# A change to a kernel

A Trainium2 kernel in raw Bass. Each change is traced through the code before it is run; then its result is given, and at the end why.

## The inputs

From the reference program:

~~~python
D_MODEL = 1024
BATCH = 1
SEQ = 2048
DEPTH = 2
DEC_BATCH = 8
DEC_SEQ = 16
PAST_LEN = 256
CHUNK = 64
N_A_LAYERS = DEPTH // 2
N_B_LAYERS = DEPTH - N_A_LAYERS
CONV_WIDTH = 3
D_CONV = D_MODEL
N_HEADS = 16
HEAD_DIM = 64
D_ATTN = N_HEADS * HEAD_DIM
Q_BLOCK = 128
EPS = 1e-6
kernel_name = "yoco_shortconv_stickbreaking_step"
_drawn_inputs = setup_inputs
def setup_inputs(seed: int = 0) -> dict:
    key = jax.random.key(seed)
    ks = jax.random.split(key, 20)
    f32 = jnp.float32
    nrm = lambda k, shape, s: jax.random.normal(k, shape, f32) * s
    return {
        "x_prompt": nrm(ks[0], (BATCH, SEQ, D_MODEL), 1.0),
        "x_sample": nrm(ks[1], (DEC_BATCH, DEC_SEQ, D_MODEL), 1.0),
        "state_conv": nrm(ks[2], (N_A_LAYERS, DEC_BATCH, CONV_WIDTH - 1, D_CONV), 1.0),
        "cache_k": nrm(ks[3], (DEC_BATCH, PAST_LEN, N_HEADS, HEAD_DIM), 1.0),
        "cache_v": nrm(ks[4], (DEC_BATCH, PAST_LEN, N_HEADS, HEAD_DIM), 1.0),
        "a_norm_pre": 1.0 + nrm(ks[5], (N_A_LAYERS, D_MODEL), 0.02),
        "a_w_in": nrm(ks[6], (N_A_LAYERS, D_MODEL, 4 * D_CONV), D_MODEL ** -0.5),
        "a_conv_w": nrm(ks[7], (N_A_LAYERS, CONV_WIDTH, D_CONV), CONV_WIDTH ** -0.5),
        "a_w_out": nrm(ks[8], (N_A_LAYERS, D_CONV, D_MODEL), D_CONV ** -0.5),
        "a_norm_post": 1.0 + nrm(ks[9], (N_A_LAYERS, D_MODEL), 0.02),
        "kv_norm": 1.0 + nrm(ks[10], (D_MODEL,), 0.02),
        "w_k": nrm(ks[11], (D_MODEL, D_ATTN), D_MODEL ** -0.5),
        "w_v": nrm(ks[12], (D_MODEL, D_ATTN), D_MODEL ** -0.5),
        "b_norm_pre": 1.0 + nrm(ks[13], (N_B_LAYERS, D_MODEL), 0.02),
        "b_w_in": nrm(ks[14], (N_B_LAYERS, D_MODEL, 2 * D_ATTN), D_MODEL ** -0.5),
        "b_w_out": nrm(ks[15], (N_B_LAYERS, D_ATTN, D_MODEL), D_ATTN ** -0.5),
        "b_norm_post": 1.0 + nrm(ks[16], (N_B_LAYERS, D_MODEL), 0.02),
    }
def setup_inputs(seed=0):
    import zlib
    import numpy as np
    out = dict(_drawn_inputs(seed))
    spreads = {}
    factors = {'a_norm_post': 3.278, 'kv_norm': 2.886, 'b_norm_pre': 4.149, 'b_norm_post': 4.945}
    for name, (base, spread) in spreads.items():
        noise = np.random.default_rng([zlib.crc32(name.encode()), seed]).standard_normal(out[name].shape)
        drawn = base * np.exp(spread * noise) if base else spread * noise
        out[name] = __import__('jax').numpy.asarray(drawn.astype(out[name].dtype))
    for name, factor in factors.items():
        out[name] = (out[name] * factor).astype(out[name].dtype)
    return out
~~~

## The kernel

This version passes the check below. Parts that the changes do not touch are left out, as marked.

~~~python
import concourse.bass as bass
from concourse import mybir
from contextlib import ExitStack
import itertools
import numpy as np
F32 = mybir.dt.float32
F32R = mybir.dt.float32r
ALU = mybir.AluOpType
ACT = mybir.ActivationFunctionType
P = 128
D = 1024
KT = D // P
SEQ = 2048
NB, NQ = 8, 16
T = SEQ + NB * NQ
NT = T // P
PAST = 256
H, HD = 16, 64
SCALE = HD ** -0.5
EPS = 1e-6
CW = 3
GROUPS = [(0, 512), (512, 512), (1024, 384), (1408, 384), (1792, 384)]
NG = len(GROUPS)
QT = SEQ // P
QG = 4
NGQ = QT // QG
MASKED = -1e30
def nothing(*_):
    pass
def token_tiles(eng, first, second, third=nothing, slots=2):
    def step(j, k):
        at = lambda k: (j + k // slots, k % slots)
# ... lines 33 to 50 left out
def apart(eng, passed):
    eng.sem_inc(passed, 1)
# ... lines 53 to 55 left out
def make_tools(nc, ctx):
    def sb(name, shape, dt=F32):
        return ctx.enter_context(nc.sbuf_tensor(name, shape, dt))
    def pb(name, shape):
        return ctx.enter_context(nc.psum_tensor(name, shape, F32))
    sems = []
    def sem(name):
        sems.append(nc.alloc_semaphore(name))
        return sems[-1]
    def give_back():
        nc.clear_and_free_semaphores(sems)
        nc.all_engine_barrier()
    ctx.callback(give_back)
# ... lines 69 to 75 stand in the diff
        x_in = sb("n_x", [P, S, D])
        xs = sb("n_xs", [P, S, D])
        junk = sb("n_junk", [P, D])
        ss = sb("n_ss", [P, S])
# ... lines 80 to 85 left out
        eps_set, ident_loaded, consts_loaded = sem("n_eps_set"), sem("n_ident_loaded"), sem("n_consts_loaded")
        raw_loaded, gain_loaded, next_loaded = sem2("n_raw_loaded"), sem("n_gain_loaded"), sem("n_next_loaded")
        hi_ready, scaled, split = sem("n_w_hi"), sem("n_w_scaled"), sem("n_w_split")
        projected, passed, warm = sem("n_projected"), sem("n_passed"), sem("n_warm")
        HK = KT // 2
        raw, _, _, (gain, _) = room
        block = ctx.enter_context(nc.Block())
        @block.sync
        def _(sp):
            def load(j, s):
                sp.wait_ge(xs_ready[s], j)
                if is_sample(j, s, S):
                    src = x_sample
                else:
                    src = x_prompt[bass.ds((S * j + s) * P, P), :]
                sp.dma_start(x_in[:, s, :], src).then_inc(x_loaded[s], 16)
            for t in range(S):
                load(0, t)
                if t == 0:
                    sp.dma_start(ident[:, :], ident_in).then_inc(ident_loaded, 16)
            for m in range(2):
                sp.dma_start(raw[:, m, :, :], order[m][0](0)).then_inc(raw_loaded[m], 16)
# ... lines 108 to 111 left out
            for dst, src in consts:
                sp.dma_start(dst, src, allow_slow_non_contiguous=True).then_inc(consts_loaded, 16)
            sp.wait_ge(consts_loaded, 16 * len(consts))
        @block.gpsimd
        def _(pool):
            load_gains(pool, [gain], [gain_in], gain_loaded)
            pool.wait_ge(gain_loaded, 16)
            for s in range(2):
# ... lines 120 to 123 left out
                pool.dma_start(raw[:, s, :, :], order[2 + s][0](0)).then_inc(next_loaded, 16)
            pool.wait_ge(next_loaded, 32)
        @block.scalar
        def _(act):
            act.wait_ge(eps_set, 1)
            act.activation(std[:, 0:1], epsb[:, :], ACT.Sqrt).then_inc(warm, 1)
            act.wait_ge(warm, 1)
            def sums(j, s):
# ... lines 132 to 136 left out
                act.activation(std[:, s:s + 1], ss[:, s:s + 1], ACT.Sqrt, scale=1.0 / D,
                               bias=epsb[:, :]).then_inc(std_ready[s], 1)
            def high(j, s):
                t = S * j + s
                for h in range(2):
                    act.wait_ge(turned[h], t + 1 + S * h)
                    act.activation(xh[:, h * HK:(h + 1) * HK, bass.ds(t * P, P)], ps[:, h, :, :],
                                   ACT.Copy).then_inc(hi_done[h], 1)
            token_tiles(act, sums, high, slots=S)
        @block.vector
        def _(dve):
            dve.memset(epsb[:, :], EPS).then_inc(eps_set, 1)
            def scale(j, s):
# ... lines 150 to 153 left out
                dve.tensor_scalar(xs[:, s, :], x_in[:, s, :], rstd[:, s:s + 1], None,
                                  ALU.mult).then_inc(xs_ready[s], 1)
            def low(j, s):
                t = S * j + s
                at = bass.ds(t * P, P)
                for h in range(2):
                    half = slice(h * HK, (h + 1) * HK)
                    dve.wait_ge(hi_done[h], t + 1)
# ... lines 162 to 170 stand in the diff
            pe.wait_ge(ident_loaded, 16)
            def project_group(g, kt0, kt1):
                a, n = GROUPS[g]
                if kt0 == 0:
# ... lines 175 to 177 left out
                mm = project(pe, pg[g][:, 0:n], room[1][0], room[2][0], xh, xl, a, n, kt0, kt1)
                if kt1 == KT:
                    mm.then_inc(projected, 1)
            for t in range(NT):
                j, s = divmod(t, S)
                pe.wait_ge(xs_ready[s], j + 1)
                for h in range(2):
                    wait_past(pe, lo_done[h], t)
                    for i in range(HK):
                        kt = h * HK + i
                        mm = pe.transpose(ps[:, h, i, :], xs[:, s, kt * P:(kt + 1) * P], ident[:, :])
                    mm.then_inc(turned[h], 1)
# ... lines 190 to 195 left out
def stream_room(nc, ctx, tag, n_gains):
    new = lambda name, shape, dt=F32: ctx.enter_context(nc.sbuf_tensor(tag + name, shape, dt))
# ... lines 198 to 205 left out
    for tile, src in zip(gains, sources):
# ... lines 207 to 255 left out
def project(pe, out, w_h, w_l, x_h, x_l, a, n, kt0=0, kt1=KT):
    for kt in range(kt0, kt1):
# ... lines 258 to 260 left out
        mm = pe.matmul(out, w_l[:, kt, :], x_h[:, kt, r], start=False, stop=(kt == KT - 1))
    return mm
def phase_conv(nc, order, room, pg, st_rows, cw_all, ident, xh, xl, y_t, y_stored, e_stored, conv_p, conv_s):
    with ExitStack() as ctx:
        sb, pb, sem, sem2 = make_tools(nc, ctx)
# ... lines 266 to 278 left out
        passed = sem("c_passed")
# ... lines 280 to 301 left out
        def _(pe):
            for c in range(KT):
                mm = pe.transpose(pm[:, 0, c * 16:(c + 1) * 16], st_rows[:, c * P:(c + 1) * P],
# ... lines 305 to 307 left out
            def projections(c, first_m):
                for m in range(first_m, 4):
                    s = m % 2
                    pe.wait_ge(w_ready[s], 2 * c + m // 2 + 1)
                    for g, (a, n) in enumerate(GROUPS):
                        pe.wait_ge(evac[(m - 1) % 4], NG * c + g + 1)
                        mm = project(pe, pg[g][:, 0:n], wh[s], wl[s], xh, xl, a, n)
# ... lines 315 to 319 left out
            for c in range(KT):
                mm = pe.transpose(pm[0:18, c // 4, (c % 4) * P:(c % 4 + 1) * P], edge[:, c, :], ident[:, :])
# ... lines 322 to 389 left out
def out_weights(nc, ctx, tag):
    wh = ctx.enter_context(nc.sbuf_tensor(tag + "wh", [P, KT, D], F32R))
    at = (nc.sbuf_base + 31) // 32 * 32
# ... lines 393 to 399 left out
X_PARTS = [(0, 2 * i, 2 * i + 2) for i in range(FIRST_PARTS)] + [(1, 0, KT // 2), (1, KT // 2, KT)]
X_PARTS += [(g, 0, KT) for g in range(2, NG)]
def split_high(act, x32, xh, x_hi, first, end):
    for g, k0, k1 in X_PARTS[first:end]:
        a, n = GROUPS[g]
        act.activation(xh[:, k0:k1, a:a + n], x32[:, k0:k1, a:a + n], ACT.Copy).then_inc(x_hi, 1)
def split_low(dve, x32, xh, xl, x_hi, x_lo, first, end):
    for i in range(first, end):
        g, k0, k1 = X_PARTS[i]
# ... lines 409 to 412 left out
def phase_out(nc, tag, y_t, y_stored, e_stored, w_out, post_gain, x_prompt, x_sample, ident, epsb, out_prompt, out_sample,
              x32, xh, xl, x_hi, x_lo, stored, begin_next):
    with ExitStack() as ctx:
        sb, pb, sem, sem2 = make_tools(nc, ctx)
# ... lines 417 to 431 left out
        consts, passed = sem(tag + "consts"), sem(tag + "passed")
# ... lines 433 to 440 left out
        def _(sp):
            def load_y(j, s):
                sp.dma_start(y_in[:, s, :, :], y_view[:, :, bass.ds((2 * j + s) * P, P)]).then_inc(y_loaded[s], 16)
            def load(j, s):
# ... lines 445 to 448 left out
                src = x_sample if is_sample(j, s) else x_prompt[bass.ds((2 * j + s) * P, P), :]
# ... lines 450 to 461 left out
        def _(pool):
            def store(j, s):
                pool.wait_ge(summed[s], j + 1)
                apart(pool, passed)
                dst = out_sample if is_sample(j, s) else out_prompt[bass.ds((2 * j + s) * P, P), :]
# ... lines 467 to 579 left out
VW = 512
NVH = D // VW
# ... lines 582 to 585 left out
        sb, pb, sem, sem2 = make_tools(nc, ctx)
        sb("v_x_room", [P, KT * T])
        room = whole_room(sb, "v_", room)
        raw, wh, wl, (gain_kv, gain_b) = room
        hi = sb("v_hi", [P, 2, 512], F32R)
        lo = sb("v_lo", [P, 512], F32R)
# ... lines 592 to 594 left out
        vh = at_top("v_vh", [P, KT, VW], F32R, 0)
        vl, v_raw = (at_top("v_" + n, [P, KT, VW], dt, KT * VW * 4) for n, dt in (("vl", F32R), ("v_raw", F32)))
        pg = [pb(f"v_pg{g}", [P, 512]) for g in range(NG)]
# ... lines 598 to 600 left out
        passed, passed_sp = sem("v_passed"), sem("v_passed_sp")
# ... lines 602 to 605 left out
        v_loaded, v_hi, v_ready = sem2("v_v_loaded", KT), sem("v_v_hi"), sem("v_v_ready")
# ... lines 607 to 609 left out
        NV = NVH * NT
# ... lines 611 to 839 left out
Z_W = 512
ORDER = list(reversed(range(NGQ)))
UNITS = [(g, kp) for g in ORDER for kp in reversed(range(g + 1))]
# ... lines 843 to 846 left out
LEAD = 3800
PE_AT, ACT_AT, DVE_AT, POOL_AT, SP_AT = 0, 0, 600, 900, 1000
ZS, TS, US, KS, PS, AS, LAG = 2, 3, 4, 4, 8, 4, 2
# ... lines 850 to 854 left out
TOP_SIZE, EARLY_SIZE = 16 * SEQ, 8 * SEQ + 4 * (SEQ - FIRST_Q)
# ... lines 856 to 873 left out
PIECE_AT = run_up(piece_width(n) for n in range(N_PIECE))
# ... lines 875 to 903 left out
    for at, gx, m, part in chunks(pr):
# ... lines 905 to 916 left out
        self.top = top
        self.q, self.kh, self.kl = (at_top("a_" + n, [P, SEQ], F32R, at)
                                    for n, at in (("q0", Q_AT), ("kh0", KH_AT), ("kl0", KL_AT)))
# ... lines 920 to 924 left out
        for dst, top, bottom in self.sources:
# ... lines 926 to 937 left out
        _, top, bottom = self.sources[0]
        for part, src in ((slice(0, HD), top), (slice(HD, P), bottom)):
            sp.dma_start(self.q[part, 0:FIRST_Q].bitcast(F32), src[0:HD, 0:FIRST_Q]).then_inc(loaded, 16)
def phase_attend(nc, x_d, qz_v, w_room, qh_t, ql_t, kh_t, kl_t, sz_t, v_prompt, ident, oa_t, ob_t,
                 late, at_top, early, o_stored, ahead):
    with ExitStack() as ctx:
        sb, pb, sem, sem2 = make_tools(nc, ctx)
# ... lines 945 to 952 left out
        v_in = sb("a_v_in", [P, 2, QT, HD])
        a = sb("a_a", [P, US, QG, Z_W])
        keep = sb("a_keep", [P, KS, Z_W + 1])
        prod = sb("a_prod", [P, PS, Z_W + 2])
        ath = sb("a_ath", [P, AS, QG * P], F32R)
        atl = sb("a_atl", [P, AS, QG * P], F32R)
# ... lines 959 to 965 left out
        restart = pb("a_restart", [P, Z_W])
        assert nc.sbuf_base <= early.top - (TOP_SIZE - EARLY_SIZE)
        passed, passed_sp, q_rest = sem("a_passed"), sem("a_passed_sp"), sem("a_q_rest")
        qk_loaded, v_loaded = sem2("a_qk_loaded"), sem2("a_v_loaded")
        v_hi, v_ready = sem2("a_v_hi"), sem2("a_v_ready")
        z_ready, z_used, scanned, weighted = (sem("a_" + n) for n in ("z_ready", "z_used", "scanned", "weighted"))
        t_ready, at_hi, at_split, av_done = (sem("a_" + n) for n in ("t_ready", "at_hi", "at_split", "av_done"))
        ends_set, restart_set, o_read = sem("a_ends_set"), sem("a_restart_set"), sem("a_o_read")
# ... lines 974 to 1112 left out
        def _(pe):
# ... lines 1114 to 1131 left out
            def multiply(pr, hh, b):
                u, j = BLOCKS[b]
                c0, kb = block_from(b), QG * UNITS[u][1] + j
# ... lines 1135 to 1143 left out
            def value(pr, hh, b):
# ... lines 1145 to 1152 left out
                for q in range(block_from(b) // P, QG):
                    mm = pe.transpose(pt[:, turn_slot(hh, b), q * P:(q + 1) * P],
# ... lines 1155 to 1159 left out
            def chunk(pr, gx, m, part):
# ... lines 1161 to 1170 left out
                for k in range(PART_KT):
# ... lines 1172 to 1175 left out
                    mm = pe.matmul(pq[:, 0:n], wl[m][:, kt, :], x_h, start=False, stop=(kt == KT - 1))
# ... lines 1177 to 1191 left out
        def _(act):
            act.sem_inc(z_used, ZS)
            def score(pr, hh, n):
# ... lines 1195 to 1201 left out
                act.activation(keep[:, n % KS, 0:w], pz[:, n % ZS, 0:w], ACT.Sigmoid,
                               scale=-SCALE).then_inc(z_used, 1)
# ... lines 1204 to 1286 left out
        def _(pool):
# ... lines 1288 to 1296 left out
            def split_v(pr, hh):
                pool.wait_ge(v_loaded[hh], 16 * (pr + 1))
                apart(pool, passed)
                pool.tensor_copy(v2[hh][:, :, 0, :], v_in[:, hh, :, :]).then_inc(v_hi[hh], 1)
                pool.wait_ge(v_hi[hh], pr + 1)
                pool.tensor_tensor(v2[hh][:, :, 1, :], v_in[:, hh, :, :], v2[hh][:, :, 0, :].bitcast(F32),
                                   ALU.subtract).then_inc(v_ready[hh], 1)
# ... lines 1304 to 1335 left out
class Ahead:
# ... lines 1337 to 1350 left out
    def load_keys(self, sp, b):
        for kb in range(PAST // P):
            sp.dma_start(self.k_in[:, kb, :], self.cache_k[b, kb * P:(kb + 1) * P, :]).then_inc(self.k_loaded, 16)
    def load_sample(self, sp):
        self.load_keys(sp, 0)
        for dst, src in zip(self.new, self.new_from):
            sp.dma_start(dst[:, :, :], feature_major(src)[:, :, SEQ:T]).then_inc(self.new_loaded, 16)
    def load_y(self, sp, u, s):
        tok = bass.ds((QT - 1 - u) * P, P)
        for i, v in enumerate(self.y_from):
            sp.dma_start(self.y_in[:, s, i, :, :], feature_major(v)[:, :, tok]).then_inc(self.y_loaded[s], 16)
    def load_x(self, sp, u, s):
        sp.dma_start(self.x_io[:, s, :], self.x1[bass.ds((QT - 1 - u) * P, P), :]).then_inc(self.x_loaded[s], 16)
    def load_heads(self, sp, u, kts):
        tok = slice((QT - 1 - u) * P, (QT - u) * P)
        for i, v in enumerate(self.y_from[:2]):
            sp.dma_start(self.y_in[:, u, i, kts, :], feature_major(v)[:, kts, tok]).then_inc(self.y_loaded[u], 16)
    def load_tile(self, sp, u):
        tok = slice((QT - 1 - u) * P, (QT - u) * P)
        self.load_heads(sp, u, slice(0, KT - 1))
        sp.dma_start(self.y_in[:, u, 2, :, :], feature_major(self.y_from[2])[:, :, tok]).then_inc(self.y_loaded[u], 16)
# ... lines 1372 to 1378 stand in the diff
        NK, KB = PAST + NQ, PAST // P
        HP = KT // 2
# ... lines 1381 to 1386 stand in the diff
        y_loaded, x_loaded = ahead.y_loaded, ahead.x_loaded
        wh = sb("g_wh", [P, KT, D], F32R)
        gain = sb("g_gain", [P, D])
        yh, yl = ([at_weights(f"g_{n}{s}", [P, KT, P], F32R, (2 * i + s) * KT * P * 4) for s in range(2)]
                  for i, n in enumerate(("yh", "yl")))
# ... lines 1392 to 1406 stand in the diff
        w_hi, w_lo = sem("g_w_hi"), sem("g_w_lo")
        gain_loaded, passed, passed_sp = sem("g_gain_loaded"), sem("g_passed"), sem("g_passed_sp")
        y_sum, y_whole, y_hi, y_lo = sem2("g_y_sum"), sem2("g_y_whole"), sem2("g_y_hi"), sem2("g_y_lo")
        stored = sem2("g_stored")
        mm_done, squared, std_ready, rstd_ready = (sem("g_mm_done"), sem("g_squared"), sem("g_std_ready"),
                                                   sem("g_rstd_ready"))
        normed, summed = sem("g_normed"), sem("g_summed")
# ... lines 1414 to 1420 stand in the diff
        assert NB == KT and QT == 2 * NB
        def rounds(first, end):
            for r in range(first, end):
# ... lines 1424 to 1429 left out
            step(NB - 1)
        def is_step(j, *which):
            return isinstance(j, int) and j in which
        @block.sync
        def _(sp):
# ... lines 1435 to 1441 stand in the diff
                    apart(sp, passed_sp)
                    ahead.load_y(sp, 2 * j + 3, 1)
                if not is_step(j, 0):
                    sp.wait_ge(stored[1], 16 * j)
                    apart(sp, passed_sp)
                    ahead.load_x(sp, 2 * j + 1, 1)
                if not is_step(j, NB - 1):
                    sp.wait_ge(av_done, 2 * j + 2)
                    apart(sp, passed_sp)
                    load_v(j + 1)
                sp.wait_ge(stored[0], 16 * j + 16)
                apart(sp, passed_sp)
                if not is_step(j, NB - 1):
                    ahead.load_x(sp, 2 * j + 2, 0)
                else:
                    sp.dma_start(x_io[:, 0, :], ahead.x1[SEQ:T, :]).then_inc(x_loaded[0], 16)
                if not is_step(j, NB - 2, NB - 1):
                    sp.wait_ge(k_turned, NROUND * j + 2 * NROUND)
                    apart(sp, passed_sp)
                    ahead.load_keys(sp, j + 2)
                if not is_step(j, NB - 1):
                    sp.wait_ge(y_lo[0], j + 2)
                    apart(sp, passed_sp)
                    if is_step(j, NB - 2):
                        sp.dma_start(y_in[:, 0, 2, :, :], feature_major(ahead.y_from[2])[:, :, SEQ:T])\
# ... lines 1467 to 1472 stand in the diff
            ahead.load_keys(sp, 1)
            for s in range(2):
                sp.wait_ge(o_stored[s], 32 * H * NGQ // 2)
            sp.wait_ge(y_lo[0], 1)
            ahead.load_y(sp, 2, 0)
            steps(sp, step)
        @block.gpsimd
        def _(pool):
            def pads(b):
                at_b = bass.ds(b * NQ, NQ)
                for top in range(2):
                    rows = slice(top * HD, (top + 1) * HD)
                    for pad, q in ((pad_h, qh), (pad_l, ql)):
                        pool.tensor_copy(pad[rows, :, :].rearrange("p f (i r) -> p f i r", r=PAD)
                                         [:, :, :, top * NQ:(top + 1) * NQ],
                                         q[rows, :, at_b].rearrange("p (f i) t -> p f i t", f=2)).then_inc(small, 1)
                    pool.wait_ge(small, 6 * b + 2 * (top + 1))
# ... lines 1490 to 1495 stand in the diff
                dst = out_sample if is_step(j, NB) else out_prompt[bass.ds((QT - 1 - s - 2 * j) * P, P), :]
                pool.dma_start(dst, x_io[:, s, :]).then_inc(stored[s], 16)
            def step(j):
                if not is_step(j, 0):
                    store(j - 1, 1)
                if not is_step(j, NB - 1):
                    pool.wait_ge(z_ready, 2 * j + 2)
                    apart(pool, passed)
                    pool.wait_ge(small, 6 * j + 6)
# ... lines 1505 to 1516 stand in the diff
            pool.wait_ge(stored[0], 16 * (NB + 1))
            pool.wait_ge(stored[1], 16 * NB)
        @block.tensor
        def _(pe):
# ... lines 1521 to 1526 left out
            def half(j, s, n):
# ... lines 1528 to 1530 left out
                for kt in range(KT):
                    mm = products(s, n, kt)
                if n == 1:
                    mm.then_inc(mm_done, 1)
            def turn_keys(b, first, end):
# ... lines 1536 to 1542 stand in the diff
                    for i in range(4):
                        cols = slice((i0 + i) * P, (i0 + i + 1) * P)
                        mm = pe.transpose(pka[:, slot, i, :], k_in[:, kb, cols], ident[:, :])
                    mm.then_inc(k_turned, 1)
            def score(b):
                pe.wait_ge(small, 6 * (b + 1))
                pe.wait_ge(k_lo, NROUND * (b + 1))
                for f in range(2):
                    if not is_step(b, 0):
                        pe.wait_ge(picked, 2 * HP * (b - 1) + HP * (f + 1))
                    for i in range(HP):
                        hi, lo = (pad[:, f, i * P:(i + 1) * P] for pad in (pad_h, pad_l))
                        kh, kl = (kt[:, HP * f + i, :] for kt in (kth, ktl))
# ... lines 1556 to 1563 stand in the diff
                else:
# ... lines 1565 to 1581 stand in the diff
                    pe.wait_ge(picked, 2 * HP * b + HP * (f + 1))
                    pe.transpose(pka[:, f, 0, :], own[:, f, :], ident[:, :]).then_inc(o_turned, 1)
            def step(j):
                if is_step(j, 0):
                    for kt in range(KT):
                        pe.wait_ge(w_lo, kt + 1)
                        for s, n in ((0, 0), (0, 1), (1, 0)):
                            pe.wait_ge(y_lo[s], 1)
                            mm = products(s, n, kt)
                            if kt == KT - 1 and (s, n) == (0, 1):
                                mm.then_inc(mm_done, 1)
# ... lines 1593 to 1607 left out
                if is_step(j, 0):
                    half(j, 1, 1)
                turn_out(j)
                if not is_step(j, NB - 1):
                    score(j + 1)
                if not is_step(j, 0):
# ... lines 1614 to 1620 left out
        def _(act):
            def high_keys(b, first, end):
                for r, slot, kb, i0 in rounds(first, end):
                    act.wait_ge(k_turned, NROUND * b + r + 1)
                    act.activation(kth[:, i0:i0 + 4, kb * P:(kb + 1) * P], pka[:, slot, :, :],
                                   ACT.Copy).then_inc(k_hi, 1)
# ... lines 1627 to 1639 stand in the diff
                    for top in range(2):
                        rows = slice(top * HD, (top + 1) * HD)
                        mine = pka[rows, f, 0, :].rearrange("p (i g q) -> p i g q", g=2, q=NQ)[:, :, top, :]
                        act.activation(o_t[rows, HP * f:HP * (f + 1), bass.ds(b * NQ, NQ)], mine,
                                       ACT.Copy).then_inc(o_read, 1)
            def high(j, s):
                act.wait_ge(y_whole[s], j + 1)
                if not is_step(j, 0):
                    act.wait_ge(mm_done, 2 * j + s - 1)
                act.activation(yh[s][:, :, :], y_in[:, s, 0, :, :], ACT.Copy).then_inc(y_hi[s], 1)
            def rms(j, s):
                u = 2 * j + s
                act.wait_ge(mm_done, u + 1)
                if not is_step(j, 0) or s == 1:
# ... lines 1654 to 1656 left out
                act.activation(std[:, s:s + 1], ss[:, s:s + 1], ACT.Sqrt, scale=1.0 / D,
                               bias=epsb[:, :]).then_inc(std_ready, 1)
            def high_weights(first, end):
                for kt in range(first, end):
                    act.wait_ge(w_loaded[kt], 16)
                    act.activation(wh[:, kt, :], raw[:, kt, :], ACT.Copy).then_inc(w_hi, 1)
            def step(j):
# ... lines 1664 to 1674 left out
                if not is_step(j, NB - 1):
# ... lines 1676 to 1687 left out
        def _(dve):
            def low_keys(b, first, end):
                for r, slot, kb, i0 in rounds(first, end):
                    cols = slice(kb * P, (kb + 1) * P)
                    dve.wait_ge(k_hi, NROUND * b + r + 1)
                    dve.tensor_tensor(ktl[:, i0:i0 + 4, cols], pka[:, slot, :, :],
                                      kth[:, i0:i0 + 4, cols].bitcast(F32), ALU.subtract).then_inc(k_lo, 1)
# ... lines 1695 to 1704 stand in the diff
                    for i in range(HP):
                        rows = slice(2 * NQ * i, 2 * NQ * (i + 1))
                        dve.tensor_copy(own[rows, f, :], pzo[rows, f, i * P:(i + 1) * P]).then_inc(picked, 1)
            def whole(j, s):
                y = y_in[:, s, 0, :, :]
                dve.wait_ge(y_loaded[s], 48 * (j + 1) + 32)
                dve.tensor_tensor(y, y, y_in[:, s, 1, :, :], ALU.add).then_inc(y_sum[s], 1)
                dve.wait_ge(y_sum[s], j + 1)
                dve.tensor_tensor(y, y, y_in[:, s, 2, :, :], ALU.mult).then_inc(y_whole[s], 1)
            def whole_sample():
                dve.wait_ge(y_loaded[0], 48 * NB + 32 + 16)
                dve.wait_ge(o_read, 4 * NB)
                dve.tensor_tensor(y_in[:, 0, 0, :, :], o_t[:, :, :], y_in[:, 0, 2, :, :], ALU.mult)                   .then_inc(y_whole[0], 1)
            def low(j, s):
                dve.wait_ge(y_hi[s], j + 1)
                dve.tensor_tensor(yl[s][:, :, :], y_in[:, s, 0, :, :], yh[s][:, :, :].bitcast(F32),
                                  ALU.subtract).then_inc(y_lo[s], 1)
            def tail(j, s):
# ... lines 1723 to 1726 left out
                dve.scalar_tensor_tensor(xn[:, :], ph[:, s, :], rstd[:, s:s + 1], gain[:, :],
                                         ALU.mult, ALU.mult).then_inc(normed, 1)
                dve.wait_ge(normed, u + 1)
                dve.wait_ge(x_loaded[s], 16 * (j + 1))
                dve.tensor_tensor(x_io[:, s, :], xn[:, :], x_io[:, s, :], ALU.add).then_inc(summed, 1)
            def low_weights(first, end):
                for kt in range(first, end):
                    dve.wait_ge(w_hi, kt + 1)
                    dve.tensor_tensor(wl[:, kt, :], raw[:, kt, :],
                                      wh[:, kt, :].bitcast(F32), ALU.subtract).then_inc(w_lo, 1)
            def step(j):
# ... lines 1738 to 1743 stand in the diff
                if not is_step(j, NB - 1):
                    low_keys(j + 1, 2, NROUND)
                pick(j)
                if not is_step(j, NB - 1):
# ... lines 1748 to 1750 left out
                    scan(j + 1)
            whole(0, 0)
            low_keys(0, 0, NROUND)
            whole(0, 1)
# ... lines 1755 to 1761 stand in the diff
            steps(dve, step)
            whole_sample()
            low(NB, 0)
            tail(NB - 1, 1)
# ... lines 1766 to 1772 stand in the diff
    kp, vp, ks, vs = heads(k_prompt), heads(v_prompt), heads(k_sample), heads(v_sample)
    def scratch(name, shape):
        return nc.dram_tensor(name, shape, F32, kind="Internal").ap()
    y_t, qh_t, ql_t, kh_t, kl_t, sz_t, oa_t, ob_t = (
        scratch(n, [D, T]) for n in ("y_t", "qh_t", "ql_t", "kh_t", "kl_t", "sz_t", "oa_t", "ob_t"))
    x1 = scratch("x1", [T, D])
    x_d = scratch("x_d", [NGX, P, KT, 2, PW])
    with ExitStack() as ctx:
# ... lines 1781 to 1789 stand in the diff
        at_weights = lambda name, shape, dt, at: nc.alloc_sbuf_tensor_at(name, shape, dt, offset=w_at + at)
        at_top = lambda name, shape, dt, at: nc.alloc_sbuf_tensor_at(name, shape, dt,
                                                                     offset=top - (TOP_SIZE - EARLY_SIZE) + at)
        y_stored, e_stored = sem2("c_y_stored", NG), sem("c_e_stored")
        early = Early(sem, sem2, at_top, top, qh_t, ql_t, kh_t, kl_t)
        with ExitStack() as act_ctx:
            slab_at = (nc.sbuf_base + 31) // 32 * 32
            act_ctx.enter_context(nc.sbuf_tensor("slab", [P, KT * T], F32))
            at_slab = lambda name, dt: nc.alloc_sbuf_tensor_at(name, [P, KT, T], dt, offset=slab_at)
            with ExitStack() as conv_ctx:
                new = lambda name, shape, dt=F32: conv_ctx.enter_context(nc.sbuf_tensor(name, shape, dt))
                xh, st_rows, cw_all = new("a_xh", [P, KT, T], F32R), new("st_rows", [NB * 2, D]), new("cw_all", [P, KT, CW])
                xl = at_slab("a_xl", F32R)
                room = whole_room(new, "c_", w_room)
                order = conv_order(a_w_in[0], room)
# ... lines 1805 to 1812 stand in the diff
                           conv_s[0].rearrange("b w d -> (b w) d"))
            x32, xl = at_slab("b_x32", F32), at_slab("b_xl", F32R)
            xh = nc.alloc_sbuf_tensor_at("b_xh", [P, KT, T], F32R, offset=(nc.sbuf_base + 31) // 32 * 32)
# ... lines 1816 to 1820 left out
            phase_out(nc, "f_", y_t, y_stored, e_stored, a_w_out[0], a_norm_post[0], xp, xsm, ident, epsb, x1[0:SEQ, :],
                      x1[SEQ:T, :], x32, xh, xl, x_hi, x_lo, x1_stored, begin_next=lambda pool, sem: begin_stream(
                          pool, w_room, first, [kv_norm, b_norm_pre[0]], sem, "f_next_",
                          sem("f_next_split")))
            phase_keys(nc, k_v, w_v, qz_v, w_room, ident, x32, xh, xl, x_hi, x_lo, x1_stored, x_d, qh_t, ql_t, kh_t,
                       kl_t, kp, vp, ks, vs, early, at_top)
        late_at = (nc.sbuf_base + 31) // 32 * 32
        ctx.enter_context(nc.sbuf_tensor("late", [P, LATE_SIZE // 4], F32))
        late = lambda name, shape, dt, at: nc.alloc_sbuf_tensor_at(name, shape, dt, offset=late_at + at)
        o_stored = sem2("a_o_stored")
        ahead = Ahead(sem, sem2, late, at_top, qh_t, ql_t, kh_t, kl_t, cache_k.rearrange("b t h d -> b t (h d)"), oa_t,
# ... lines 1832 to 1838 stand in the diff
_OUTS = [(1, SEQ, D), (NB, NQ, D), (1, 1, 2, D), (1, NB, 2, D), (1, SEQ, H, HD), (1, SEQ, H, HD),
         (NB, NQ, H, HD), (NB, NQ, H, HD)]
def kernel(**inputs):
    import concourse.bacc as bacc
    from concourse.bass_utils import run_bass_kernel_spmd
# ... lines 1844 to 1850 stand in the diff
    build(nc, *args)
    r = run_bass_kernel_spmd(nc, [{"in_" + n: a for n, a in arrays.items()}], core_ids=[0])
    return tuple(r.results[0][f"out_{i}"] for i in range(len(_OUTS)))
~~~

## The check

Each version is built for the chip and then run in the instruction-level simulator with its race detector on. The run must end, and the outputs must be finite and agree with the reference within bounds. A version can fail by a data race, a semaphore race, a deadlock, NaN or inf, wrong values, a read of memory that it has not written, or a refusal by the build. The simulator fills memory that was never written with NaN and refuses most reads of bytes that still belong to an earlier tile.

## Change 1, to the kernel above

~~~diff
--- before.py
+++ after.py
@@ -69,7 +69,7 @@
     def sem2(name, n=2):
         return [sem(f"{name}{i}") for i in range(n)]
     return sb, pb, sem, sem2
-def phase_norm_in(nc, x_prompt, x_sample, ident, ident_in, epsb, xh, xl, consts, rounded, order, gain_in, room, pg):
+def phase_norm_in(nc, x_prompt, x_sample, ident, ident_in, epsb, xh, xl, consts, order, gain_in, room, pg):
     with ExitStack() as ctx:
         sb, pb, sem, sem2 = make_tools(nc, ctx)
         S = 4
@@ -162,9 +162,6 @@
                     dve.tensor_tensor(xl[:, half, at], ps[:, h, :, :], xh[:, half, at].bitcast(F32),
                                       ALU.subtract).then_inc(lo_done[h], 1)
             token_tiles(dve, scale, low, slots=S)
-            dve.wait_ge(consts_loaded, 16 * len(consts))
-            for dst, src in rounded:
-                dve.tensor_copy(dst[:, :], src[:, :])
         @block.tensor
         def _(pe):
             pe.sem_inc(turned[1], S)
@@ -1372,7 +1369,7 @@
         self.load_x(sp, u, u)
 def feature_major(ap):
     return ap.rearrange("(kt p) t -> p kt t", p=P)
-def phase_finish(nc, ahead, at_weights, top, cache_v, v_sample, ident, epsb, identr, mask_r, o_stored, post_gain,
+def phase_finish(nc, ahead, at_weights, top, cache_v, v_sample, ident, epsb, first_s, o_stored, post_gain,
                  out_prompt, out_sample):
     with ExitStack() as ctx:
         sb, pb, sem, sem2 = make_tools(nc, ctx)
@@ -1381,6 +1378,7 @@
         W = HP * P
         PAD = P + 2 * NQ
         NROUND = KB * KT // 4
+        KEYS_AT = [kb * P for kb in range(KB)] + [NK - P]
         raw, wl, k_in, y_in, x_io = ahead.raw, ahead.wl, ahead.k_in, ahead.y_in, ahead.x_io
         qh, ql, knh, knl = ahead.new
         w_loaded, k_loaded, new_loaded = ahead.w_loaded, ahead.k_loaded, ahead.new_loaded
@@ -1392,15 +1390,23 @@
         xn = sb("g_xn", [P, D])
         ss, std, rstd = (sb("g_" + n, [P, 2]) for n in ("ss", "std", "rstd"))
         pad_h, pad_l = (sb(f"s_{n}", [P, 2, HP * PAD], F32R) for n in ("pad_h", "pad_l"))
-        v_in = sb("s_v_in", [P, KB, D])
-        vn_in = sb("s_vn_in", [NQ, D])
+        NV = KB + 1
+        v_at = (nc.sbuf_base + 31) // 32 * 32
+        sb("s_v_room", [P, NV * D])
+        v_in, vl = (nc.alloc_sbuf_tensor_at("s_" + n, [P, NV, D], dt, offset=v_at)
+                    for n, dt in (("v_in", F32), ("vl", F32R)))
+        vh = sb("s_vh", [P, NV, D], F32R)
         kth, ktl = (sb(f"s_{n}", [P, KT, NK], F32R) for n in ("kth", "ktl"))
         a = sb("s_a", [P, 2, NK])
-        keep = sb("s_keep", [P, 2, NK])
-        prod = sb("s_prod", [P, 2, NK + 1])
-        at = [sb(f"s_at{f}", [P, KB + 1, P]) for f in range(2)]
+        at_at = (nc.sbuf_base + 31) // 32 * 32
+        sb("s_at_room", [P, 4 * NV * P])
+        shared = lambda name, shape, dt, at: nc.alloc_sbuf_tensor_at(name, shape, dt, offset=at_at + at)
+        keep, prod = (shared("s_" + n, [P, 2, NK], F32, i * 2 * NK * 4) for i, n in enumerate(("keep", "prod")))
+        ath, atl = ([shared(f"s_{n}{f}", [P, NV, P], F32R, (2 * i + f) * NV * P * 4) for f in range(2)]
+                    for i, n in enumerate(("ath", "atl")))
+        restart = sb("s_restart", [P, NK])
         own = sb("s_own", [P, 2, P])
-        o_t = sb("s_o_t", [P, KT, P])
+        o_t = qh
         ph = pb("g_ph", [P, 2, D])
         pzo = pb("s_pzo", [P, 2, W])
         pka = pb("s_pka", [P, 2, 4, P])
@@ -1414,7 +1420,8 @@
         v_loaded, cleared, small = sem("s_v_loaded"), sem("s_cleared"), sem("s_small")
         k_turned, k_hi, k_lo = sem("s_k_turned"), sem("s_k_hi"), sem("s_k_lo")
         z_ready, z_used, scanned, weighted = sem("s_z_ready"), sem("s_z_used"), sem("s_scanned"), sem("s_weighted")
-        a_turned, at_ready, av_done = sem("s_a_turned"), sem("s_at_ready"), sem("s_av_done")
+        v_hi, v_ready, restart_set = sem("s_v_hi"), sem("s_v_ready"), sem("s_restart_set")
+        a_turned, at_hi, at_ready, av_done = sem("s_a_turned"), sem("s_at_hi"), sem("s_at_ready"), sem("s_av_done")
         picked, o_turned, o_read = sem("s_picked"), sem("s_o_turned"), sem("s_o_read")
         assert nc.sbuf_base <= top - (TOP_SIZE - EARLY_SIZE)
         block = ctx.enter_context(nc.Block())
@@ -1435,7 +1442,7 @@
             def load_v(b):
                 for kb in range(KB):
                     sp.dma_start(v_in[:, kb, :], cache_v[b, kb * P:(kb + 1) * P, :]).then_inc(v_loaded, 16)
-                sp.dma_start(vn_in[:, :], v_sample[bass.ds(b * NQ, NQ), :]).then_inc(v_loaded, 16)
+                sp.dma_start(v_in[P - NQ:P, KB, :], v_sample[bass.ds(b * NQ, NQ), :]).then_inc(v_loaded, 16)
             def step(j):
                 if not is_step(j, NB - 1):
                     sp.wait_ge(y_lo[1], j + 1)
@@ -1467,6 +1474,7 @@
                           .then_inc(y_loaded[0], 16)
                     else:
                         ahead.load_y(sp, 2 * j + 4, 0)
+            sp.wait_ge(cleared, 4)
             load_v(0)
             sp.dma_start(gain[:, :], post_gain.partition_broadcast(P)).then_inc(gain_loaded, 16)
             sp.wait_ge(k_turned, NROUND)
@@ -1490,6 +1498,13 @@
                     apart(pool, passed)
                 for dst, src in ((kth, knh), (ktl, knl)):
                     pool.tensor_copy(dst[:, :, PAST:NK], src[:, :, at_b]).then_inc(small, 1)
+            def split_v(b):
+                pool.wait_ge(v_loaded, 16 * NV * (b + 1))
+                apart(pool, passed)
+                pool.tensor_copy(vh[:, :, :], v_in[:, :, :]).then_inc(v_hi, 1)
+                pool.wait_ge(v_hi, b + 1)
+                pool.tensor_tensor(vl[:, :, :], v_in[:, :, :], vh[:, :, :].bitcast(F32),
+                                   ALU.subtract).then_inc(v_ready, 1)
             def store(j, s):
                 pool.wait_ge(summed, 2 * j + s + 1)
                 apart(pool, passed)
@@ -1505,12 +1520,21 @@
                     apart(pool, passed)
                     pads(j + 1)
                 store(j, 0)
+                if not is_step(j, NB - 1):
+                    split_v(j + 1)
+            pool.memset(v_in[:, KB, :], 0.0).then_inc(cleared, 1)
             for pad in (pad_h, pad_l):
                 pool.memset(pad[:, :, :].bitcast(F32), 0.0).then_inc(cleared, 1)
-            pool.memset(prod[:, :, NK:NK + 1], 1.0).then_inc(cleared, 1)
-            pool.wait_ge(cleared, 3)
+            pool.memset(a[:, :, NK - 1:NK], 0.0).then_inc(cleared, 1)
+            pool.wait_ge(cleared, 4)
             pool.wait_ge(new_loaded, 64)
             pads(0)
+            for s in range(2):
+                pool.wait_ge(o_stored[s], 32 * H * NGQ // 2)
+            apart(pool, passed)
+            pool.memset(restart[:, 0:PAST], 0.0).then_inc(restart_set, 1)
+            pool.tensor_copy(restart[:, PAST:NK], first_s[:, :]).then_inc(restart_set, 1)
+            split_v(0)
             steps(pool, step)
             store(NB - 1, 1)
             store(NB, 0)
@@ -1536,7 +1560,7 @@
                 if first == 0:
                     pe.wait_ge(k_loaded, 16 * KB * (b + 1))
                     if not is_step(b, 0):
-                        pe.wait_ge(at_ready, 4 * b)
+                        pe.wait_ge(at_ready, 2 * b)
                 for r, slot, kb, i0 in rounds(first, end):
                     if r >= 2:
                         pe.wait_ge(k_lo, NROUND * b + r - 1)
@@ -1556,8 +1580,8 @@
                         o = pzo[:, f, 0:NK]
                         pe.matmul(o, hi, kh, start=(i == 0), stop=False)
                         pe.matmul(o, hi, kl, start=False, stop=False)
-                        pe.matmul(o, lo, kh, start=False, stop=False)
-                    pe.matmul(pzo[:, f, PAST:NK], identr[:, :], mask_r[:, :], start=False, stop=True)                        .then_inc(z_ready, 1)
+                        mm = pe.matmul(o, lo, kh, start=False, stop=(i == HP - 1))
+                    mm.then_inc(z_ready, 1)
             def turn_weights(b):
                 if not is_step(b, 0):
                     pe.wait_ge(o_read, 4 * b)
@@ -1565,17 +1589,20 @@
                     pe.wait_ge(k_lo, NROUND)
                 for f in range(2):
                     pe.wait_ge(weighted, 2 * b + f + 1)
-                    for kb in range(KB):
-                        pe.transpose(pka[:, f, kb, :], a[:, f, kb * P:(kb + 1) * P], ident[:, :])
-                    pe.transpose(pka[0:NQ, f, KB, :], a[:, f, PAST:NK], ident[:, :]).then_inc(a_turned, 1)
+                    for kb, k0 in enumerate(KEYS_AT):
+                        mm = pe.transpose(pka[:, f, kb, :], a[:, f, k0:k0 + P], ident[:, :])
+                    mm.then_inc(a_turned, 1)
             def weigh(b):
-                pe.wait_ge(v_loaded, 16 * (KB + 1) * (b + 1))
+                pe.wait_ge(v_ready, b + 1)
                 for f in range(2):
-                    pe.wait_ge(at_ready, 4 * b + 2 * (f + 1))
+                    pe.wait_ge(at_ready, 2 * b + f + 1)
                     cols = slice(f * W, (f + 1) * W)
-                    for kb in range(KB):
-                        pe.matmul(pzo[:, f, :], at[f][:, kb, :], v_in[:, kb, cols], start=(kb == 0), stop=False)
-                    pe.matmul(pzo[:, f, :], at[f][0:NQ, KB, :], vn_in[:, cols], start=False, stop=True)                        .then_inc(av_done, 1)
+                    o = pzo[:, f, :]
+                    for kb in range(NV):
+                        pe.matmul(o, ath[f][:, kb, :], vh[:, kb, cols], start=(kb == 0), stop=False)
+                        pe.matmul(o, ath[f][:, kb, :], vl[:, kb, cols], start=False, stop=False)
+                        mm = pe.matmul(o, atl[f][:, kb, :], vh[:, kb, cols], start=False, stop=(kb == NV - 1))
+                    mm.then_inc(av_done, 1)
             def turn_out(b):
                 pe.wait_ge(k_lo, NROUND * ((b + 2) if not is_step(b, NB - 1) else NB))
                 for f in range(2):
@@ -1627,13 +1654,12 @@
             def squash(b):
                 for f in range(2):
                     act.wait_ge(z_ready, 2 * b + f + 1)
-                    act.activation(a[:, f, :], pzo[:, f, 0:NK], ACT.Sigmoid, scale=SCALE)
+                    act.activation(a[:, f, 0:NK - 1], pzo[:, f, 0:NK - 1], ACT.Sigmoid, scale=SCALE)
                     act.activation(keep[:, f, :], pzo[:, f, 0:NK], ACT.Sigmoid, scale=-SCALE).then_inc(z_used, 1)
             def weights(b):
                 for f in range(2):
                     act.wait_ge(a_turned, 2 * b + f + 1)
-                    act.activation(at[f][:, 0:KB, :], pka[:, f, 0:KB, :], ACT.Copy).then_inc(at_ready, 1)
-                    act.activation(at[f][0:NQ, KB, :], pka[0:NQ, f, KB, :], ACT.Copy).then_inc(at_ready, 1)
+                    act.activation(ath[f][:, :, :], pka[:, f, 0:NV, :], ACT.Copy).then_inc(at_hi, 1)
             def out(b):
                 for f in range(2):
                     act.wait_ge(o_turned, 2 * b + f + 1)
@@ -1695,10 +1721,16 @@
             def scan(b):
                 for f in range(2):
                     dve.wait_ge(z_used, 2 * b + f + 1)
-                    dve.tensor_tensor_scan(prod[:, f, 0:NK][:, ::-1], keep[:, f, :][:, ::-1],
-                                           keep[:, f, :][:, ::-1], 1.0, ALU.mult, ALU.bypass).then_inc(scanned, 1)
+                    dve.tensor_tensor_scan(prod[:, f, :][:, ::-1], keep[:, f, :][:, ::-1],
+                                           restart[:, ::-1], 0.0, ALU.mult, ALU.add).then_inc(scanned, 1)
                     dve.wait_ge(scanned, 2 * b + f + 1)
-                    dve.tensor_tensor(a[:, f, :], a[:, f, :], prod[:, f, 1:NK + 1], ALU.mult).then_inc(weighted, 1)
+                    dve.tensor_tensor(a[:, f, 0:NK - 1], a[:, f, 0:NK - 1], prod[:, f, 1:NK],
+                                      ALU.mult).then_inc(weighted, 1)
+            def low_weighted(b):
+                for f in range(2):
+                    dve.wait_ge(at_hi, 2 * b + f + 1)
+                    dve.tensor_tensor(atl[f][:, :, :], pka[:, f, 0:NV, :], ath[f][:, :, :].bitcast(F32),
+                                      ALU.subtract).then_inc(at_ready, 1)
             def pick(b):
                 for f in range(2):
                     dve.wait_ge(av_done, 2 * b + f + 1)
@@ -1738,6 +1770,7 @@
                 if not is_step(j, 0):
                     tail(j - 1, 1)
                     low(j, 1)
+                low_weighted(j)
                 if not is_step(j, NB - 1):
                     low_keys(j + 1, 0, 2)
                 tail(j, 0)
@@ -1755,7 +1788,8 @@
             low(0, 0)
             low(0, 1)
             low_weights(0, KT // 2)
-            dve.wait_ge(cleared, 3)
+            dve.wait_ge(cleared, 4)
+            dve.wait_ge(restart_set, 2)
             scan(0)
             low_weights(KT // 2, KT)
             dve.wait_ge(gain_loaded, 16)
@@ -1766,7 +1800,7 @@
             tail(NB, 0)
 def build(nc, x_prompt, x_sample, state_conv, cache_k, cache_v, a_norm_pre, a_w_in, a_conv_w, a_w_out,
           a_norm_post, kv_norm, w_k, w_v, b_norm_pre, b_w_in, b_w_out, b_norm_post, ident_in,
-          mask_s_in, y_prompt, y_sample, conv_p, conv_s, k_prompt, v_prompt, k_sample, v_sample):
+          first_s_in, y_prompt, y_sample, conv_p, conv_s, k_prompt, v_prompt, k_sample, v_sample):
     flat = lambda ap: ap.rearrange("b t d -> (b t) d")
     heads = lambda ap: ap.rearrange("b t h d -> (b t) (h d)")
     xp, xsm, yp, ysm = flat(x_prompt), flat(x_sample), flat(y_prompt), flat(y_sample)
@@ -1781,9 +1815,7 @@
         sb, pb, sem, sem2 = make_tools(nc, ctx)
         ident = sb("ident", [P, P])
         epsb = sb("eps", [P, 1])
-        mask_s = sb("mask_s", [P, NQ])
-        identr = sb("identr", [P, P], F32R)
-        mask_sr = sb("mask_sr", [P, NQ], F32R)
+        first_s = sb("first_s", [P, NQ])
         w_at = (nc.sbuf_base + 31) // 32 * 32
         w_room = stream_room(nc, ctx, "w_", 2)
         top = (nc.sbuf_top - EARLY_SIZE) // 32 * 32
@@ -1805,8 +1837,8 @@
                 consts = [(st_rows[:, :], state_conv[0].rearrange("b w d -> (b w) d"))]
                 consts += [(cw_all[:, :, w], a_conv_w[0, w].rearrange("(c p) -> p c", p=P)) for w in range(CW)]
                 pg = [conv_ctx.enter_context(nc.psum_tensor(f"c_pg{g}", [P, 512], F32)) for g in range(NG)]
-                consts += [(mask_s[:, :], mask_s_in)]
-                phase_norm_in(nc, xp, xsm, ident, ident_in, epsb, xh, xl, consts, [(identr, ident), (mask_sr, mask_s)],
+                consts += [(first_s[:, :], first_s_in)]
+                phase_norm_in(nc, xp, xsm, ident, ident_in, epsb, xh, xl, consts,
                               order, a_norm_pre[0], room, pg)
                 phase_conv(nc, order, room, pg, st_rows, cw_all, ident, xh, xl, y_t, y_stored, e_stored,
                            conv_p[0, 0],
@@ -1832,7 +1864,7 @@
                       ob_t, sz_t, b_w_out[0], x1)
         phase_attend(nc, x_d, qz_v, w_room, qh_t, ql_t, kh_t, kl_t, sz_t, vp, ident, oa_t, ob_t,
                      late, at_top, early, o_stored, ahead)
-        phase_finish(nc, ahead, at_weights, top, cache_v.rearrange("b t h d -> b t (h d)"), vs, ident, epsb, identr, mask_sr,
+        phase_finish(nc, ahead, at_weights, top, cache_v.rearrange("b t h d -> b t (h d)"), vs, ident, epsb, first_s,
                      o_stored, b_norm_post[0], yp, ysm)
 _INS = ["x_prompt", "x_sample", "state_conv", "cache_k", "cache_v", "a_norm_pre", "a_w_in", "a_conv_w",
         "a_w_out", "a_norm_post", "kv_norm", "w_k", "w_v", "b_norm_pre", "b_w_in", "b_w_out", "b_norm_post"]
@@ -1844,7 +1876,7 @@
     nc = bacc.Bacc("TRN2", target_bir_lowering=False, num_devices=1)
     arrays = {name: np.ascontiguousarray(inputs[name]) for name in _INS}
     arrays["ident"] = np.eye(P, dtype=np.float32)
-    arrays["mask_s"] = np.where(np.arange(NQ)[None, :] >= np.arange(P)[:, None] % NQ, MASKED, 0.0)\
+    arrays["first_s"] = np.where(np.arange(NQ)[None, :] == np.arange(P)[:, None] % NQ, 1.0, 0.0)\
         .astype(np.float32)
     args = [nc.dram_tensor("in_" + n, a.shape, F32, kind="ExternalInput").ap() for n, a in arrays.items()]
     args += [nc.dram_tensor(f"out_{i}", s, F32, kind="ExternalOutput").ap() for i, s in enumerate(_OUTS)]
~~~

### Trace

1. The hunks, in order.
- `phase_norm_in`: parameter `rounded`, a DVE wait and its copies go.
- `phase_finish` signature: `first_s` replaces `identr`, `mask_r`.
- `KEYS_AT` = [0, 128, 144], with NK = 272.
- SBUF: `v_in` and `vl` share [P, 3, D]; `vh` is new; `keep`/`prod` share `s_at_room` with `ath`/`atl`; `restart` is new; `o_t = qh`.
- Semaphores: `v_hi`, `v_ready`, `restart_set`, `at_hi` are new; `at_ready` now counts 2 per b.
- SP: new V rows go to `v_in[112:128, 2]`; a `cleared` wait precedes `load_v(0)`.
- Pool: `split_v`, four memsets, the `restart` fill.
- PE: no mask matmul, three full transposes, nine F32R products per f.
- ACT: `squash` writes 271 columns of `a`; `weights` writes `ath`.
- DVE: scan with `restart`; `low_weighted`; new waits.
- `build`: `first_s` replaces the mask and the rounded identity.

2. Does removing the rounded copies leave a reader? The printed users of `identr` and `mask_r` are the removed score matmul and its parameters. The `first_s` DMA stays in `consts`, and SP still executes `sp.wait_ge(consts_loaded, 16 * len(consts))` in the first phase. `first_s` is therefore loaded long before Pool copies it.

3. Is the new scan the same mathematics? Reversed, the state is keep·state + restart, starting from 0. For a row with q = 5, restart is 1 at column 261 only. Columns 271..262 give 0, 261 gives 1, and 260 gives keep[260]. The product `a[k]*prod[k+1]` is sigmoid at k = 260 and 0 at k ≥ 261, which is the old strict mask (column ≥ q masked). For q = 15 the 1 falls at 271, and k = 270 is the last live key. Column 271 of `a` is masked for every q and is memset to 0. Its memset increments `cleared`, DVE waits 4 before `scan(0)`, and PE follows through `weighted`. The values close.

4. Does the overlapping key block double count? Block 2 transposes columns 144..271. Its rows 0..111 are old keys 144..255, and rows 112..127 are the new keys. `v_in[:, KB, :]` is zeroed on all partitions, and the DMA fills only 112..127. `vl` lies on `v_in`, so after `split_v` rows 0..111 hold 0 − 0 = 0, and the zeros survive for every b. No double count.

5. V buffers. SP waits `cleared` 4, and the Pool increments are 1 + 2 + 1 = 4. `split_v(b)` waits 48(b+1); three DMAs per b give 48. `v_hi` stands between the two Pool operations. `load_v(j+1)` follows `sp.wait_ge(av_done, 2 * j + 2)`, after the last PE read of `vl` and `vh`. The next `split_v` waits for that load, so `vh` is safe as well.

6. Can the waits form a cycle? Pool at step j runs pads(j+1), store(j, 0), then split_v(j+1). The load needs `av_done` 2j+2 and `stored[1]` 16j, both from earlier work. store(j, 0) needs tail(j, 0), which does not need weigh(j+1). `turn_keys(j+1)` waits `at_ready` 2(j+1), produced by `low_weighted(j)`, which DVE issues before `low_keys(j+1, 0, 2)`. `low_weighted(7)` brings the count to 16. No cycle appears in the printed lines.

7. `o_t = qh`: is a q column overwritten too early? out(b) writes columns 16b..16b+15. pads(b) read those first, `small` 6(b+1) gates score(b), and `o_turned` follows it. pads(b+1) touches other columns. Dtype: `load_sample` uses SP to fill `dst[:, :, :]` from F32 DRAM without a bitcast. The Trainium skill's DMA page says an SP DMA cannot cast, so these tiles read as F32 and no rounding is added. The declaration itself is left out.

8. `pka` and `pzo`. `pka[:, f, 0:3]` fits its four slots. ACT reads it first, DVE reads it after `at_hi`, and PE reuses it after `at_ready`. The last `lo, kh` matmul covers the same 272 columns as the group and carries stop. `mm` increments `z_ready` once per f. This matches the waits of `squash`.

9. Bytes of `s_at_room`: 4·3·128·4 = 6144 in all.
- keep[f=0]: 0..1088
- keep[f=1]: 1088..2176
- prod[f=0]: 2176..3264
- prod[f=1]: 3264..4352
- ath[0]: 0..1536
- ath[1]: 1536..3072
- atl[0]: 3072..4608
- atl[1]: 4608..6144

`squash(b+1)` writes keep after `z_ready`, from score(b+1), which PE issues after weigh(b). The PE page states that matmuls complete in program order, so the old ath and atl reads are finished. That direction is closed.

10. The other direction: does ath[0] land on a keep row still being read? ACT waits `a_turned` 2b+1 for f = 0. PE raises that after `pe.wait_ge(weighted, 2 * b + f + 1)`, that is 2b+1, from DVE's f = 0 multiply. DVE's f = 1 scan comes after that multiply in its stream and reads keep[1], bytes 1088..2176. ACT writes ath[0], bytes 0..1536. Bytes 1088..1535 overlap by 448 per partition. With b = 3, ACT may write at `a_turned` = 7, from `weighted` = 7, while the scan of f = 1 has not yet led to `weighted` = 8. ath[1] is gated by `weighted` 2b+2 and is safe; atl is written by DVE behind `at_hi`.

11. Could other waits order it? At b = 0, DVE runs `scan(0)` and then `low_weights(KT // 2, KT)`. PE's step 0 begins with products that wait `w_lo` up to 8. If `turn_weights(0)` follows them, the f = 1 scan is finished. For b ≥ 1, `w_lo` no longer helps. DVE's first increments after scan(b) come from tail(b−1, 1) and low(b, 1). A PE wait on `y_lo[1]` ahead of `turn_weights(b)` would order the pair. The middle of PE's step and the start of ACT's step are left out. The printed waits inside `turn_weights` and `weights` supply no such edge. The old `at` tiles had their own bytes, so the old program never needed one.

12. `restart`, `vh` and space. Pool waits both `o_stored` before writing either, and DVE waits `restart_set` 2, matching two increments. Growth is vh 12288, the at room −1288 against the old keep/prod/at, restart +1088 and o_t −4096, about 8 KB net. The limit is an assert whose base is left out, so the total cannot be formed. Whether the shifted `kth` meets storage still being read is equally unseen.

13. Weighing. Scan values, zero rows, V reuse and counts all close. The riskiest access is ACT's ath[0] write over keep[1], which no printed wait separates from DVE's f = 1 scan for b ≥ 1. A hidden PE wait may cover it. The forecast is a data race in SBUF, with a pass as the close alternative.

Verdict before the run: it fails with a data race (chance of passing: 45 in 100).

### Result

The version read memory that it had not written, or went out of bounds.

~~~text
RuntimeError: Attempt to read data for sbuf tensor s_v_in_27166 (id: 110) accessed memory that's potentially conflicting with
  - s_vl_27167 (line 1396, 
~~~

## Trying a fix

The message refuses a read of `s_v_in`; its line 1396 is the declaration that change 1 uses for both `v_in` and `vl`. `split_v(0)` writes all of `vl`, 128 partitions by three blocks, over `v_in`. `load_v(1)` rewrites blocks 0 and 1, but only partitions 112 to 127 of block 2. `split_v(1)` then reads all of `v_in`, and partitions 0 to 111 of block 2 still belong to `vl`. Their value, zero, does not matter to that rule. The repair must give these bytes one owner: a single F32R tile, viewed as F32 for load, memset and split. Zeroing again for each b would need another handoff between Pool and SP. Tiles in `s_at_room` are rewritten before each read. The overlap of step 10 is mended too: `weights` waits for both turns.

~~~diff
--- before.py
+++ after.py
@@ -1392,8 +1392,6 @@
         pad_h, pad_l = (sb(f"s_{n}", [P, 2, HP * PAD], F32R) for n in ("pad_h", "pad_l"))
         NV = KB + 1
-        v_at = (nc.sbuf_base + 31) // 32 * 32
-        sb("s_v_room", [P, NV * D])
-        v_in, vl = (nc.alloc_sbuf_tensor_at("s_" + n, [P, NV, D], dt, offset=v_at)
-                    for n, dt in (("v_in", F32), ("vl", F32R)))
+        vl = sb("s_vl", [P, NV, D], F32R)
+        v_in = vl[:, :, :].bitcast(F32)
         vh = sb("s_vh", [P, NV, D], F32R)
         kth, ktl = (sb(f"s_{n}", [P, KT, NK], F32R) for n in ("kth", "ktl"))
@@ -1659,5 +1657,5 @@
             def weights(b):
                 for f in range(2):
-                    act.wait_ge(a_turned, 2 * b + f + 1)
+                    act.wait_ge(a_turned, 2 * b + 2)
                     act.activation(ath[f][:, :, :], pka[:, f, 0:NV, :], ACT.Copy).then_inc(at_hi, 1)
             def out(b):
~~~

With one tile no read meets another owner, and the zeros stay written for every b; size and offset are unchanged. The wait for 2b + 2 puts ACT's `ath` writes behind `weighted` 2b + 2, hence behind the second scan. PE waits for nothing from ACT between its two turns, so no cycle forms. Left risks are slicing a bitcast view, the values, and races over storage from the earlier phase, which the first stop may have hidden. Chance of passing: 76 in 100.

The patched version was refused by the build.

~~~text
DOES NOT COMPILE: [INTERNAL_ERROR] [NCC_INLA001] Unhandled exception with message: === BIR verification failed ===
Reason: Instruction output is consumed by FP32r matmult I-27710 but is not rounded to FP32r
Instruction: I-27176
Opcode: DMACopy
Instruction Source: (DMACopy: I-27176)Source Kernel "kernel:"File "kernel.py",line 1442
Output index: 0
Argument AP:
Access Pattern: [[3072,128],[1,1024]]
Offset: 0
Memory Location: {s_vl}@SB<0,143488>(128x12288)#Internal DebugInfo: <s_vl||[128, 3, 1024]>
~~~

### A second try, on top of the first

The run shows that the patch of the first try fell short, at the build; the cause itself was not tested by a simulation. Line 1442 is the DMA of `load_v`. It wrote `{s_vl}`, rows of 3072 elements, through the F32 view. Through that view this DMA does not round, and PE multiplies that same tile as F32R, so the build refuses it. `v_in` and `vl` must therefore stay separate declarations over the shared bytes, as change 1 had them. The first message's arithmetic then stands: at b ≥ 1 partitions 0 to 111 of `v_in[:, KB, :]` must be written again through `v_in`. `split_v` is the place: its `v_loaded` wait follows SP's `av_done` wait, and the DMA fills only partitions 112 to 127, so no handoff is needed. `cleared` reaches 4 + (b + 1) there.

~~~diff
--- before.py
+++ after.py
@@ -1392,6 +1392,8 @@
         pad_h, pad_l = (sb(f"s_{n}", [P, 2, HP * PAD], F32R) for n in ("pad_h", "pad_l"))
         NV = KB + 1
-        vl = sb("s_vl", [P, NV, D], F32R)
-        v_in = vl[:, :, :].bitcast(F32)
+        v_at = (nc.sbuf_base + 31) // 32 * 32
+        sb("s_v_room", [P, NV * D])
+        v_in, vl = (nc.alloc_sbuf_tensor_at("s_" + n, [P, NV, D], dt, offset=v_at)
+                    for n, dt in (("v_in", F32), ("vl", F32R)))
         vh = sb("s_vh", [P, NV, D], F32R)
         kth, ktl = (sb(f"s_{n}", [P, KT, NK], F32R) for n in ("kth", "ktl"))
@@ -1500,4 +1502,6 @@
                 pool.wait_ge(v_loaded, 16 * NV * (b + 1))
                 apart(pool, passed)
+                pool.memset(v_in[0:P - NQ, KB, :], 0.0).then_inc(cleared, 1)
+                pool.wait_ge(cleared, 5 + b)
                 pool.tensor_copy(vh[:, :, :], v_in[:, :, :]).then_inc(v_hi, 1)
                 pool.wait_ge(v_hi, b + 1)
~~~

Each split now reads only bytes last written through `v_in`: two whole blocks by DMA, 112 partitions by memset and 16 by DMA. Pool has already waited for `cleared` 4, so the later increments come after all that SP and DVE count, and no semaphore race arises. Space is unchanged. The risks are a second fault that neither stopped run reached, such as a race with the earlier phase's storage, and values not yet compared. Chance of passing: 76 in 100.

The patched version passed the check.

The pass confirms that the ownership refusal is gone; the version was not run on a chip. The memset only quiets the check: it writes zeros over zeros. "Zeroing again for each b would need another handoff between Pool and SP" is false: in block 2 partitions 0 to 111 lie apart from the DMA's, and `split_v` has already waited for the load. "The repair must give these bytes one owner" is false too: the passing version keeps two tiles on them. The build's refusal calls for two declarations, not for shared bytes. "PE waits for nothing from ACT between its two turns" holds only for direct waits: `weighted` 2b + 2 needs `z_used` 2b + 2 from ACT's `squash(b)`. No cycle follows, because `squash(b)` serves both f and must come before `weights(b)` in any case. The 2b + 2 wait, tested only with the rest, gives up copying `ath[0]` while f = 1 is turned.

## Why change 1 failed

The deciding rule is the check's own: bytes belong to the tile that last wrote them, and most reads under another name, this one among them, are refused, whatever their value. Before the change no second tile lay on `v_in`, and the new rows had `vn_in`, which each load filled whole.

By the code, those partitions held 0 − 0 = 0 at every b. The overlay alone would do no harm on a chip (not run).

The trace in hindsight. Step 4 went wrong. It wrote that "`vl` lies on `v_in`" and that "the zeros survive for every b". The arithmetic was right, but it was never asked under which name those bytes were last written. The three destinations of `load_v(1)`, set beside the full read in `split_v(1)`, were all in printed lines. Step 5 checked only the ordering of the same buffer and called it closed. Step 13 then counted the zero rows and V reuse as closed, which they were not under the check.

The race forecast in steps 10 and 11 is not what the runs reported. The patched version waits in `weights` for `a_turned` 2b + 2, which follows DVE's f = 1 scan, so it does not have that exposure. Whether the failing version really lacked an ordering edge is not shown by these runs, and the lines of PE's and ACT's steps that would tell are left out.

Step 12's 8 KB omits the 576 bytes saved by dropping `identr` and `mask_sr`; by the declared sizes the net is 7416 bytes per partition.

To carry over. When a change lays two names over the same bytes and the loop's reload covers only part of them, list for the second trip which name last wrote each part of the next full read. Correct surviving values do not satisfy a checker that tracks ownership by name.
